# A change to a kernel

A Trainium2 kernel in raw Bass. Each change is traced through the code before it is run; then its result is given, and at the end why.

## The inputs

From the reference program:

~~~python
D_MODEL = 1024
BATCH = 1
SEQ = 1024
DEPTH = 1
D_MIX = D_MODEL
DIFF_WIDTH = D_MIX // 2
DIFF_HEADS = 4
DIFF_QK_DIM = 64
DIFF_V_DIM = DIFF_WIDTH // DIFF_HEADS
NSA_WIDTH = D_MIX - DIFF_WIDTH
NSA_HEADS = 8
NSA_HEAD_DIM = NSA_WIDTH // NSA_HEADS
NSA_KV_HEADS = 2
NSA_GROUP = NSA_HEADS // NSA_KV_HEADS
CMP_BLOCK = 32
CMP_STRIDE = 16
CMP_HIDDEN = 256
SEL_BLOCK = 64
SEL_TOPK = 8
N_LOCAL_BLOCKS = 2
FORCE_BONUS = 1000.0
WINDOW = 512
Q_BLOCK = 128
SEL_Q_BLOCK = 32
RMS_EPS = 1e-6
NEG_BIG = -1e30
COL_DIFF_Q = DIFF_HEADS * 2 * DIFF_QK_DIM
COL_DIFF_K = DIFF_HEADS * 2 * DIFF_QK_DIM
COL_DIFF_V = DIFF_WIDTH
COL_DIFF_Z = DIFF_WIDTH
COL_NSA_Q = NSA_WIDTH
COL_NSA_KV = 6 * NSA_KV_HEADS * NSA_HEAD_DIM
COL_NSA_Z = NSA_WIDTH
COL_NSA_GATE = 3 * NSA_HEADS
IN_COLS = COL_DIFF_Q + COL_DIFF_K + COL_DIFF_V + COL_DIFF_Z + COL_NSA_Q + COL_NSA_KV + COL_NSA_Z + COL_NSA_GATE
D_SSM = D_MODEL
SSM_HEAD_DIM = 64
SSM_HEADS = D_SSM // SSM_HEAD_DIM
SSM_GROUPS = 2
def setup_inputs(seed=0):
    out = dict(first_inputs(seed))
    for name, value in second_inputs(seed + 1).items():
        if name != "x":
            out[name + "_2"] = value
    return out
def setup_inputs(seed=0):
    import zlib
    import numpy as np
    out = dict(_drawn_inputs(seed))
    spreads = {}
    factors = {'norm_g': 2.929,
     'diff_q_norm_g': 5.6,
     'diff_k_norm_g': 7.11,
     'diff_lambda_q1': 64.0,
     'diff_lambda_k2': 3.408,
     'diff_subln_g': 17.455,
     'nsa_q_norm_g': 8.0,
     'nsa_k_norm_g': 8.0,
     'cmp_pos': 4.133,
     'cmp_b1': 8.0,
     'conv_b_2': 105.2,
     'd_skip_2': 200.0,
     'attn_sink_2': 62.125,
     'norm_mix_pre_2': 6.099,
     'a_log_2': 3.181,
     'ssm_norm_2': 29.694,
     'norm_mix_post_2': 22.71,
     'norm_mlp_pre_2': 22.489,
     'norm_mlp_post_2': 26.641}
    for name, (base, spread) in spreads.items():
        noise = np.random.default_rng([zlib.crc32(name.encode()), seed]).standard_normal(out[name].shape)
        drawn = base * np.exp(spread * noise) if base else spread * noise
        out[name] = __import__('jax').numpy.asarray(drawn.astype(out[name].dtype))
    for name, factor in factors.items():
        out[name] = (out[name] * factor).astype(out[name].dtype)
    return out
~~~

## The kernel

This version passes the check below. Parts that the changes do not touch are left out, as marked.

~~~python
import math
from contextlib import ExitStack
import concourse.bass as bass
from concourse import mybir
F32 = mybir.dt.float32
F32R = mybir.dt.float32r
BF16 = mybir.dt.bfloat16
I32 = mybir.dt.int32
ALU = mybir.AluOpType
ACT = mybir.ActivationFunctionType
AX_X = mybir.AxisListType.X
P = 128
SEQ = 1024
DM = 1024
NT = SEQ // P
KT = DM // P
EPS = 1e-6
MASKED = -1e30
# ... lines 19 to 24 left out
HD = 64
CMP_BLOCK, CMP_STRIDE, CMP_HIDDEN = 32, 16, 256
N_CMP = (SEQ - CMP_BLOCK) // CMP_STRIDE + 1
SEL_BLOCK = 64
N_SEL = SEQ // SEL_BLOCK
WINDOW = 512
# ... lines 31 to 33 left out
SSM_HEADS = 16
# ... lines 35 to 37 left out
ATT_HEADS = 16
ATT_KV = 4
WIN2 = 128
C_Z, C_XBC, C_DT, C_Q, C_K, C_V = 0, 1024, 2560, 2592, 3616, 3872
# ... lines 42 to 51 left out
    def at(self, name, kb, shape, dtype):
        self.n += 1
        return self.nc.alloc_sbuf_tensor_at(f"{name}_{self.n}", shape, dtype,
                                            offset=ARENA + CONST_KB * KB + int(kb * KB))
# ... lines 56 to 65 left out
class Chain:
    def __init__(self, eng, sem):
        self.eng, self.sem, self.n = eng, sem, 0
    def link(self, ins):
        ins.then_inc(self.sem, 1)
        self.n += 1
        self.eng.wait_ge(self.sem, self.n)
def f32(ap):
    return ap.bitcast(F32)
def constants_stage(nc, sem, mem, a, S):
    C = {}
# ... lines 77 to 79 left out
    mem.kept = mem.const_at
# ... lines 81 to 83 left out
    it = mem.at("it", 100, [P, SEQ], I32)
    itw = mem.at("itw", 105, [P, WINDOW + P], I32)
    one16 = mem.at("one16", 110, [N_SEL, SEQ], F32)
    pool_s, dve_s = sem("const_pool"), sem("const_dve")
    S["gain1"] = sem("gain1")
    with nc.Block() as block:
        @block.sync
        def _(sp):
            sp.dma_start(C["gain"][:], a["norm_g"][0].partition_broadcast(P)).then_inc(S["gain1"], 16)
        @block.gpsimd
        def _(pool):
            ch = Chain(pool, pool_s)
            nc.gpsimd.iota(it[:], pattern=[[1, SEQ]], base=-(SEQ - P), channel_multiplier=-1).then_inc(pool_s, 1)
            nc.gpsimd.iota(itw[:], pattern=[[1, WINDOW + P]], base=-WINDOW, channel_multiplier=-1).then_inc(pool_s, 1)
            ch.n = 2
            ch.link(nc.gpsimd.memset(C["ident"][:], 0.0))
            ch.link(nc.gpsimd.affine_select(out=C["ident"][:], in_=C["ident"][:], compare_op=ALU.not_equal,
                                            fill=1.0, base=0, pattern=[[-1, P]], channel_multiplier=1))
            ch.link(nc.gpsimd.memset(C["eps"][:], EPS))
            ch.link(nc.gpsimd.memset(one16[:], 1.0))
            ch.link(nc.gpsimd.affine_select(out=one16[:], in_=one16[:], compare_op=ALU.is_ge, fill=0.0,
                                            base=0, pattern=[[1, SEQ]], channel_multiplier=-SEL_BLOCK))
            ch.link(nc.gpsimd.affine_select(out=one16[:], in_=one16[:], compare_op=ALU.is_ge, fill=0.0,
                                            base=SEL_BLOCK - 1, pattern=[[-1, SEQ]], channel_multiplier=SEL_BLOCK))
            ch.link(nc.gpsimd.tensor_copy(C["blk1"][:], one16[:]))
            pool.wait_ge(dve_s, 2)
            ch.link(nc.gpsimd.affine_select(out=C["dist"][:], in_=C["dist"][:], compare_op=ALU.is_ge, fill=MASKED,
                                            base=SEQ - P, pattern=[[-1, SEQ]], channel_multiplier=1))
            ch.link(nc.gpsimd.affine_select(out=C["wdist"][:], in_=C["wdist"][:], compare_op=ALU.is_ge, fill=MASKED,
                                            base=WINDOW, pattern=[[-1, WINDOW + P]], channel_multiplier=1))
            ch.link(nc.gpsimd.affine_select(out=C["wdist"][:], in_=C["wdist"][:], compare_op=ALU.is_gt, fill=MASKED,
                                            base=0, pattern=[[1, WINDOW + P]], channel_multiplier=-1))
        @block.vector
        def _(dve):
            dve.wait_ge(pool_s, 2)
            nc.vector.tensor_copy(C["dist"][:], it[:]).then_inc(dve_s, 1)
# ... lines 120 to 126 stand in the diff
    with nc.Block() as block:
        if load:
            @block.sync
            def _(sp):
                load(sp)
        @block.vector
        def _(dve):
            ch = Chain(dve, dve_chain)
            def lo(t):
# ... lines 136 to 142 stand in the diff
                                            ALU.subtract).then_inc(lo_done, 1)
            for t in range(NT):
                if t >= 2:
                    dve.wait_ge(tr_ready, (t - 1) * halves)
                prep(dve, ch, t, rowbuf[t % 2]).then_inc(rows_ready, 1)
                if t >= 1:
# ... lines 149 to 151 left out
        def _(pe):
            for t in range(NT):
                pe.wait_ge(rows_ready, t + 1)
                for h in range(halves):
                    u = t * halves + h
                    if u >= 8:
                        pe.wait_ge(lo_done, u - 7)
                    for i in range(4):
                        k = 4 * h + i
                        last = nc.tensor.transpose(psum[u % 8][:, i * P:(i + 1) * P],
                                                   rowbuf[t % 2][:, k * P:(k + 1) * P], ident[:])
                    last.then_inc(tr_ready, 1)
        @block.scalar
        def _(act):
            if act_prep:
# ... lines 167 to 177 stand in the diff
        self.act, self.dve, self.frees, self.k_needs = act, dve, frees, k_needs
        self.n_acc = NT if rows else 2 * (ncols // P)
def gemm_stage(nc, sem, name, mem, ring_kb, jobs, psum, pool_jobs=None):
    RAW, RING = 3, 3
    raw = [mem.at(f"{name}raw{i}", ring_kb + 2 * i, [P, 512], F32) for i in range(RAW)]
# ... lines 183 to 187 left out
    act_out, dve_out = sem(name + "_act_out"), sem(name + "_dve_out")
# ... lines 189 to 200 left out
    table = {w: {} for w in ("act", "dve")}
# ... lines 202 to 217 left out
        def _(sp):
            for n, (j, k) in enumerate(steps):
                if n >= RAW:
                    sp.wait_ge(lo_ready, n - RAW + 1)
                for view, c0 in jobs[j].w:
                    src = view(k)
                    dst = c0(raw[n % RAW]) if callable(c0) else raw[n % RAW][:, c0:c0 + src.shape[1]]
                    sp.dma_start(dst, src).then_inc(w_in[n % RAW], 16)
        if pool_jobs:
            @block.gpsimd
            def _(pool):
                pool_jobs(pool, act_out, dve_out, table)
# ... lines 230 to 302 left out
class Take:
    def __init__(self, run, on=lambda a: True):
        self.run, self.on = run, on
def even(a):
    return a % 2 == 0
# ... lines 308 to 313 left out
def w_view(w, col, n):
    return lambda k: w[k * P:(k + 1) * P, col:col + n]
# ... lines 316 to 331 left out
    in_s, pool_s, dve_s, act_s = sem("p1_in"), sem("p1_pool"), sem("p1_dve"), sem("p1_act")
    with nc.Block() as block:
        @block.sync
        def _(sp):
            for n, i in names:
                sp.dma_start(raw[:, i, :], a[n][0].partition_broadcast(P)).then_inc(in_s, 16)
            for i in range(3):
                sp.dma_start(raw[:, 3 + i, :], a["nsa_k_norm_g"][0, i].partition_broadcast(P)).then_inc(in_s, 16)
            for i, n in enumerate(("q1", "k1", "q2", "k2")):
                sp.dma_start(raw[:, 6 + i, :], a["diff_lambda_" + n][0].partition_broadcast(P)).then_inc(in_s, 16)
            sp.dma_start(C["subln"][:], a["diff_subln_g"][0].partition_broadcast(P)).then_inc(in_s, 16)
# ... lines 343 to 389 left out
        def _(act):
            act.wait_ge(dve_s, 20)
            nc.scalar.activation(C["lam"][:, 2:4], C["lam"][:, 0:2], ACT.Exp).then_inc(act_s, 1)
# ... lines 393 to 407 left out
    col = [sum(i.nm for i in items[:n]) for n in range(len(items))]
    banks, bank_end = [], []
    for s, (t, n) in enumerate(seq):
        it = items[n]
        blocks = [(m, hl) for hl in range(2 if it.key else 1) for m in range(it.nm)]
# ... lines 413 to 416 left out
        it = items[seq[s][1]]
# ... lines 418 to 420 left out
        s, blocks = banks[b]
        t, n = seq[s]
        it = items[n]
# ... lines 424 to 449 left out
            def evacuate(s):
                for b in range(bank_end[s - 1] if s else 0, bank_end[s]):
                    if b % 2 == 0:
                        act.wait_ge(tr_ready, b + 1)
                        for cols, dst, k in dests(b):
                            nc.scalar.activation(dst, psum[b % 8][:, cols].rearrange("p (m q) -> p m q", m=k),
                                                 ACT.Copy).then_inc(act_ev, 1)
# ... lines 457 to 503 left out
            def evacuate(s):
                for b in range(bank_end[s - 1] if s else 0, bank_end[s]):
                    if b % 2 == 1:
                        dve.wait_ge(tr_ready, b + 1)
                        for cols, dst, k in dests(b):
                            nc.vector.tensor_copy(dst, psum[b % 8][:, cols].rearrange("p (m q) -> p m q", m=k))\
                                .then_inc(dve_ev, 1)
# ... lines 511 to 540 left out
    w2 = mem.at("cw2", 142, [P, 2, 2, HD], F32)
# ... lines 542 to 553 left out
    aev, dev, h_s, hid_s = sem("c_aev"), sem("c_dev"), sem("c_h"), sem("c_hid")
# ... lines 555 to 557 left out
        src = psum[t % 4][p0:p0 + 64, :].rearrange("p (x v q) -> p x v q", x=2, v=2)
# ... lines 559 to 571 left out
        def _(pool):
            for x in range(2):
                for j in range(2):
                    nc.gpsimd.memset(hid[x][j][:], 0.0).then_inc(zero_s, 1)
            nc.gpsimd.memset(vbd[:], 0.0).then_inc(zero_s, 1)
            nc.gpsimd.memset(ones[:], 1.0).then_inc(zero_s, 1)
# ... lines 578 to 695 left out
    s_ready, e_in, e_out, p_ready = sem("cm_s"), sem("cm_ein"), sem("cm_eout"), sem("cm_p")
    t_ready, pT_ready, o_ready, chain = sem("cm_t"), sem("cm_pT"), sem("cm_o"), sem("cm_chain")
    sel_ready, selt_ready, selt_done, o_done = sem("cm_sel"), sem("cm_selt"), sem("cm_seltd"), sem("cm_od")
    one = sem("cm_one")
    with nc.Block() as block:
        @block.gpsimd
        def _(pool):
            nc.gpsimd.memset(imp[:], 0.0).then_inc(one, 1)
# ... lines 704 to 722 left out
                    last = nc.tensor.transpose(psum[2][:, b * P:(b + 1) * P], p2[:, b, :], C["ident"][:])
# ... lines 724 to 742 left out
        def _(act):
            for t in range(NT):
                act.wait_ge(e_in, t + 1)
                nc.scalar.activation(sc[t % B][:], sc[t % B][:], ACT.Exp).then_inc(e_out, 1)
                act.wait_ge(t_ready, t + 1)
                nc.scalar.activation(pT[:], psum[2][:].rearrange("p (b q) -> p b q", b=4), ACT.Copy)\
                    .then_inc(pT_ready, 1)
# ... lines 750 to 811 left out
class Unit:
    def __init__(self, t, q, k_hi, k_lo, k0, table, scale, v, dv, sel, coef, out, add,
                 k1=None, sink=None, out_free=None, out_col=0):
        self.sink, self.out_free = sink, out_free
        self.out_col = out_col
        self.t, self.q, self.k_hi, self.k_lo, self.k0, self.table, self.scale = t, q, k_hi, k_lo, k0, table, scale
        self.v, self.dv, self.sel, self.coef, self.out, self.add = v, dv, sel, coef, out, add
        self.n = ((t + 1 if k1 is None else k1) - k0) * P
        self.kt = self.n // P
def attention_stage(nc, sem, name, mem, C, units, maps, psum2, psum, x_kb, pt_kb, stat_kb, store=None,
                    width=SEQ, slots=4, ahead=2, lag=1):
    XR = slots
    x = [mem.at(f"{name}x", x_kb + width / 256 * i, [P, width], F32) for i in range(XR)]
    pt = [mem.at(f"{name}pt", pt_kb + 2 * i, [P, 4, P], F32) for i in range(4)]
    st = mem.at(f"{name}st", stat_kb, [P, 16, 8], F32)
    s_ready, m_ready, e_ready = sem(name + "_s"), sem(name + "_m"), sem(name + "_e")
    p_ready, t_ready, aev, dev = sem(name + "_p"), sem(name + "_t"), sem(name + "_aev"), sem(name + "_dev")
    o_ready, o_done, chain = sem(name + "_o"), sem(name + "_od"), sem(name + "_chain")
# ... lines 830 to 840 left out
        two = units[s // maps].n > 512
# ... lines 842 to 845 left out
        user.update((m, s) for m in mine)
# ... lines 847 to 859 left out
    def evacuate(eng, c, copy, done):
        _, k, n = chunks[c]
        eng.wait_ge(t_ready, c + 1)
        if c >= 4:
            eng.wait_ge(o_ready, chunks[c - 4][0] + 1)
        copy(pt[c % 4][:, 0:n, :], psum[4 + c % 2][:, 0:n * P].rearrange("p (k q) -> p k q", k=n))\
            .then_inc(done, 1)
# ... lines 867 to 869 left out
            def _(sp):
                store(sp, o_done)
# ... lines 872 to 921 left out
            def copy(dst, src):
                return nc.scalar.activation(dst, src, ACT.Copy)
# ... lines 924 to 1008 left out
    rowbuf = [mem.at(f"{name}rb", kb + 4 * i, [P, DM], F32) for i in range(2)]
# ... lines 1010 to 1028 left out
    transposed_stage(nc, sem, name, C["ident"], DM, t_hi, t_lo, rowbuf, prep, psum, load=load, act_prep=act_prep)
# ... lines 1030 to 1049 left out
    psum = [big[:, 512 * i:512 * (i + 1)] for i in range(8)]
# ... lines 1051 to 1059 left out
    hT = [mem.at("hT", 89 + 32 * i, [P, KT, SEQ], F32R) for i in range(2)]
# ... lines 1061 to 1072 left out
    take_z, pool_jobs = silu_store(nc, "g1", sem, zst, {3: 0, 6: 512}, scr_z, None)
# ... lines 1074 to 1127 left out
    units = []
# ... lines 1129 to 1137 left out
    mT = [mem.at("mT", 89 + 32 * i, [P, KT, SEQ], F32R) for i in range(2)]
    zt = [mem.at("zt", 8 * i, [P, DM], F32) for i in range(2)]
    rowbuf = [mem.at("mrow", 73 + 4 * i, [P, DM], F32) for i in range(2)]
# ... lines 1141 to 1194 left out
def params2_stage(nc, sem, mem, a, C, x1_out):
    mem.const_at = mem.kept
# ... lines 1197 to 1211 left out
    in_s, pool_s, act_s, dve_s = sem("p2_in"), sem("p2_pool"), sem("p2_act"), sem("p2_dve")
    with nc.Block() as block:
# ... lines 1214 to 1227 left out
        def _(pool):
# ... lines 1229 to 1233 left out
            for name, fill in (("tri", 0.0), ("trineg", MASKED)):
                for d, sign in ((0, 1), (1, -1)):
                    ch.link(nc.gpsimd.affine_select(out=C[name][:, d, :], in_=C[name][:, d, :], compare_op=ALU.is_ge,
                                                    fill=fill, base=0, pattern=[[sign, P]], channel_multiplier=-sign))
            for d, row in ((0, P - 1), (1, 0)):
                ch.link(nc.gpsimd.affine_select(out=C["edge"][:, d, :], in_=C["edge"][:, d, :],
                                                compare_op=ALU.is_equal, fill=0.0, base=-row, pattern=[[0, P]],
                                                channel_multiplier=1))
            for half in range(2):
                ch.link(nc.gpsimd.affine_select(out=hot[:], in_=hot[:], compare_op=ALU.not_equal, fill=1.0,
                                                base=-SSM_HEADS * half, pattern=[[-1, SSM_HEADS], [0, P]],
                                                channel_multiplier=1))
        @block.scalar
        def _(act):
            act.wait_ge(in_s, 16 * 11)
            nc.scalar.activation(C["nA"][:], C["nA"][:], ACT.Exp).then_inc(act_s, 1)
        @block.vector
        def _(dve):
            dve.wait_ge(act_s, 1)
            nc.vector.tensor_scalar(C["nA"][:], C["nA"][:], -1.0, None, ALU.mult).then_inc(dve_s, 1)
            dve.wait_ge(pool_s, 12)
# ... lines 1255 to 1290 stand in the diff
    diag = mem.at("cdiag", kb + 12, [P, XBC_TILES - ND, CONV, P], F32)
    acc_s, acc_taken, chain = sem("cv_acc"), sem("cv_acc_taken"), sem("cv_chain")
    diag_s, pe_s, pe_taken = sem("cv_diag"), sem("cv_pe"), sem("cv_pe_taken")
    with nc.Block() as block:
        @block.vector
        def _(dve):
            nc.vector.memset(xraw[:, :, 0:2], 0.0).then_inc(chain, 1)
            nc.vector.memset(xraw[:, :, SEQ + 2:SEQ + 4], 0.0).then_inc(chain, 1)
            dve.wait_ge(chain, 2)
            n = 2
            for j0 in range(0, ND, 2):
# ... lines 1302 to 1360 left out
    aev, dev, cb = sem("sp_aev"), sem("sp_dev"), sem("sp_cb")
# ... lines 1362 to 1474 left out
    r_ready, e_ready, g_ready = sem("sd_r"), sem("sd_e"), sem("sd_g")
# ... lines 1476 to 1560 left out
    x_ready, s_ready, st_ready, o_ready, y_done, chain = (sem("ss_x"), sem("ss_s"), sem("ss_st"), sem("ss_o"),
                                                          sem("ss_y"), sem("ss_chain"))
# ... lines 1563 to 1629 left out
def post_stage(nc, sem, name, mem, C, rows, gain_dram, res_dram, out_dram, kb, stored, wait_stored=True):
    R = 4
# ... lines 1632 to 1635 left out
    sq_s, root_s, done, chain = sem(name + "_sq"), sem(name + "_root"), sem(name + "_done"), sem(name + "_chain")
    with nc.Block() as block:
        @block.sync
        def _(sp):
            sp.dma_start(C["gain2"][:], gain_dram.partition_broadcast(P)).then_inc(g_in, 16)
            for t in range(NT):
                if t >= R:
                    sp.wait_ge(done, t - R + 1)
                sp.dma_start(res[t % R][:], res_dram[t * P:(t + 1) * P, :]).then_inc(r_in[t % R], 16)
        @block.scalar
        def _(act):
            for t in range(NT):
                if t:
                    act.wait_ge(sq_s, t)
                nc.scalar.activation(junk[:], rows[:, t, :], ACT.Square, accum_out=stat[:, 0, t:t + 1]).then_inc(sq_s, 1)
# ... lines 1651 to 1653 left out
            for t in range(NT):
                act.wait_ge(done, t + 1)
                act.dma_start(out_dram[t * P:(t + 1) * P, :], rows[:, t, :]).then_inc(stored, 16)
# ... lines 1657 to 1659 left out
        def _(dve):
            ch = Chain(dve, chain)
            dve.wait_ge(root_s, 1)
            ch.link(nc.vector.reciprocal(stat[:, 2, :], stat[:, 1, :]))
            dve.wait_ge(g_in, 16)
            for t in range(NT):
                ch.link(nc.vector.scalar_tensor_tensor(out=rows[:, t, :], in0=rows[:, t, :],
                                                       scalar=stat[:, 2, t:t + 1], in1=C["gain2"][:],
# ... lines 1668 to 1674 stand in the diff
    none = lambda eng, t: None
# ... lines 1676 to 1688 stand in the diff
                                                                              ALU.mult), odd),
                   frees=lambda acc: "act" if even(acc) else "dve")
    k_views = [(lambda k: w[k * P:(k + 1) * P, C_K:C_K + 256].rearrange("p (g d) -> p g d", g=ATT_KV),
                lambda raw, c=c: raw[:, :].rearrange("p (g c d) -> p g c d", g=ATT_KV, c=2)[:, :, c, :])
               for c in range(2)]
    def v_act(e, ch, t, ps, _):
# ... lines 1695 to 1728 stand in the diff
    z_job = lambda j, col: Job(hT, KT, [(w_view(w, col, 512), 0)], 512, True, act=take_z(j), frees=lambda t: "act")
    gemm_stage(nc, sem, "g3", mem, 153,
               [cols_job(lambda j: xraw[:, j, 2:2 + SEQ], 4 * i, C_XBC + 512 * i, 1.0) for i in range(3)]
               + [z_job(3, C_Z), z_job(4, C_Z + 512)], psum, pool_jobs=pool_jobs)
    xT = mem.at("xT", 89, [P, XBC_TILES, SEQ], F32)
    conv_stage(nc, sem, mem, C, xraw, xT, [big[:, 1024 * i:1024 * (i + 1)] for i in range(4)], 137)
    y = mem.at("y", 0, [P, NT, DM], F32)
    Brow = mem.at("Brow", 32, [P, NT, 2 * STATE], F32)
    CBT = mem.at("CBT", 40, [P, NT, SSM_GROUPS, P], F32)
    X = mem.at("Xrow", 48, [P, NT, DM], F32)
    V = {"big": big}
# ... lines 1740 to 1742 left out
    scan_prep_stage(nc, sem, mem, C, dt_raw, xT, X, Brow, CBT, V, psum, 145)
    xskip = mem.at("xskip", 89, [P, NT, DM], F32)
    scan_diag_stage(nc, sem, mem, C, X, CBT, V, y, xskip, psum, 145)
    scan_state_stage(nc, sem, mem, C, X, Brow, xT, V, y, psum, 145, 161)
# ... lines 1747 to 1751 left out
    with nc.Block() as block:
        @block.sync
        def _(sp):
            sp.dma_start(C["gain"][:], a["ssm_norm_2"][0].partition_broadcast(P)).then_inc(g_in, 16)
            for t in range(NT):
                if t >= 4:
                    sp.wait_ge(gated, t - 3)
                sp.dma_start(zt[t % 4][:], scr_z[t * P:(t + 1) * P, :]).then_inc(z_in[t % 4], 16)
            sp.wait_ge(g_in, 16)
        @block.vector
        def _(dve):
            for t in range(NT):
                dve.wait_ge(z_in[t % 4], 16 * (t // 4 + 1))
                nc.vector.tensor_tensor(y[:, t, :], y[:, t, :], zt[t % 4][:], ALU.mult).then_inc(gated, 1)
        @block.scalar
        def _(act):
            for t in range(NT):
# ... lines 1769 to 1771 left out
                nc.scalar.activation(junk[:], y[:, t, :], ACT.Square, accum_out=stat[:, 0, t:t + 1]).then_inc(sq_s, 1)
            act.wait_ge(sq_s, NT)
            nc.scalar.activation(stat[:, 1, :], stat[:, 0, :], ACT.Sqrt, scale=1.0 / DM, bias=C["eps"][:])\
                .then_inc(root_s, 1)
    mT = [mem.at("m2T", 57 + 64 * i, [P, 2 * KT, SEQ], F32R) for i in range(2)]
    rowbuf = [mem.at("m2rb", 32 + 4 * i, [P, DM], F32) for i in range(2)]
    stat2 = mem.at("ystat2", 40, [P, NT], F32)
    cp = sem("yg_cp")
    with nc.Block() as block:
        @block.vector
        def _(dve):
            nc.vector.reciprocal(stat2[:], stat[:, 1, :]).then_inc(cp, 1)
# ... lines 1784 to 1799 stand in the diff
               [Job(mT, 2 * KT, [(w_view(wo, c * 512, 512), 0)], 512, True,
                    **copy_rows(nc, lambda t, c=c: mix[:, t, c * 512:(c + 1) * 512])) for c in range(2)], psum)
    x2_out = sem("x2_out", pool_dma=True)
    post_stage(nc, sem, "p3", mem, C, mix, a["norm_mix_post_2"][0], x1_dram, x2_dram, 60, x2_out, wait_stored=False)
    end_part(nc, used)
    hT = [mem.at("h3T", 57 + 32 * i, [P, KT, SEQ], F32R) for i in range(2)]
# ... lines 1806 to 1809 left out
    def gain_loaded(eng, t):
        if t == 0:
            eng.wait_ge(g_in2, 16)
    norm_transposed(nc, sem, "n3", mem, C, lambda t: mix[:, t, :], hT[0], hT[1], psum, 121, load_gain, gain_loaded)
# ... lines 1814 to 1819 left out
    def up_job(g, half):
# ... lines 1821 to 1823 left out
        def run_act(act, ch, acc, ps, ctx):
            j, act_out, dve_out, table = ctx
            i = first + acc
            if i >= 3:
                pj, pa = (j, acc - 3) if acc >= 3 else (up_jobs[up_jobs.index(j) - 1], acc + 5)
                act.wait_ge(dve_out, table["dve"][pj, pa])
# ... lines 1830 to 1843 left out
        rows = wd[g * 1024:(g + 1) * 1024, :]
# ... lines 1845 to 1859 left out
    post_stage(nc, sem, "p4", mem, C, yo, a["norm_mlp_post_2"][0], x2_dram, out[0], 60, S["out"])
def semaphores(nc, used):
    def sem(name, pool_dma=False):
        s = nc.alloc_semaphore(name)
        if not pool_dma:
            used.append(s)
        return s
    return sem
def end_part(nc, used):
    with nc.Block() as block:
        @block.sync
        def _(sp):
            for s in used:
                sp.sem_clear(s)
    for s in used:
        nc.release_semaphore(s)
    used.clear()
def build(nc, a, out):
    mem = Mem(nc)
    S = {}
    used = []
    S["out"] = nc.alloc_semaphore("out_stored")
    sem = semaphores(nc, used)
    with ExitStack() as ctx:
        big_t = ctx.enter_context(nc.psum_tensor("banks", [P, 4096], F32))
# ... lines 1885 to 1897 stand in the diff
        "d_skip_2", "ssm_norm_2", "attn_sink_2", "w_out_2", "norm_mix_post_2", "norm_mlp_pre_2", "w_up_2",
        "w_down_2", "norm_mlp_post_2"]
def kernel(**inputs):
    import numpy as _np
    import concourse.bacc as _bacc
# ... lines 1903 to 1913 left out
~~~

## The check

Each version is built for the chip and then run in the instruction-level simulator with its race detector on. The run must end, and the outputs must be finite and agree with the reference within bounds. A version can fail by a data race, a semaphore race, a deadlock, NaN or inf, wrong values, a read of memory that it has not written, or a refusal by the build. The simulator fills memory that was never written with NaN and refuses most reads of bytes that still belong to an earlier tile.

## Change 1, to the kernel above

~~~diff
--- before.py
+++ after.py
@@ -120,7 +120,7 @@
             nc.vector.tensor_copy(C["wdist"][:], itw[:]).then_inc(dve_s, 1)
     return C
 def transposed_stage(nc, sem, name, ident, n_cols, t_hi, t_lo, rowbuf, prep, psum, load=None, act_prep=None,
-                     k0=0):
+                     act_after=None, pool_work=None):
     halves = n_cols // 512
     rows_ready, tr_ready = sem(name + "_rows"), sem(name + "_tr")
     hi_done, lo_done, dve_chain = sem(name + "_hi"), sem(name + "_lo"), sem(name + "_chain")
@@ -136,7 +136,7 @@
                 for h in range(halves):
                     u = t * halves + h
                     dve.wait_ge(hi_done, u + 1)
-                    k = k0 + 4 * h
+                    k = 4 * h
                     nc.vector.tensor_tensor(t_lo[:, k:k + 4, t * P:(t + 1) * P],
                                             psum[u % 8][:].rearrange("p (k q) -> p k q", k=4),
                                             f32(t_hi[:, k:k + 4, t * P:(t + 1) * P]),
@@ -167,11 +167,17 @@
                 act_prep(act)
             for u in range(NT * halves):
                 t, h = divmod(u, halves)
-                k = k0 + 4 * h
+                k = 4 * h
                 act.wait_ge(tr_ready, u + 1)
                 nc.scalar.activation(t_hi[:, k:k + 4, t * P:(t + 1) * P],
                                      psum[u % 8][:].rearrange("p (k q) -> p k q", k=4),
                                      ACT.Copy).then_inc(hi_done, 1)
+                if act_after and h == halves - 1:
+                    act_after(act, t)
+        if pool_work:
+            @block.gpsimd
+            def _(pool):
+                pool_work(pool)
 class Job:
     def __init__(self, A, nk, w, ncols, rows, act=None, dve=None, frees=None, k_needs=None):
         self.A, self.nk, self.w, self.ncols, self.rows = A, nk, w, ncols, rows
@@ -1255,36 +1261,256 @@
             nc.vector.tensor_copy(C["hot"][:], hot[:]).then_inc(dve_s, 1)
             nc.vector.tensor_copy(C["identr"][:], C["ident"][:]).then_inc(dve_s, 1)
             nc.vector.tensor_copy(C["trinegr"][:], C["trineg"][:]).then_inc(dve_s, 1)
-def window2_tables(nc, sem, mem, kb, tmp_kb):
+def slope2(h):
+    return 2.0 ** (-8.0 * (h + 1) / ATT_HEADS)
+def window2_tables(nc, sem, mem, tab_kb, small_kb, tmp_kb):
     n = 3 * P
-    tab = mem.at("wtab", kb, [P, ATT_HEADS, n], F32)
+    T = {"tab": mem.at("wtab", tab_kb, [P, n], BF16), "nsink": mem.at("wnsink", small_kb, [P, ATT_HEADS], F32),
+         "qscale": mem.at("wqscale", small_kb + 0.0625, [P, ATT_HEADS // 2], F32)}
     ramp = mem.at("wramp", tmp_kb, [P, n], I32)
-    base = mem.at("wbase", tmp_kb + 2, [P, n], F32)
-    neg = mem.at("wneg", tmp_kb + 4, [P, n], F32)
-    pool_s, dve_s = sem("wt_pool"), sem("wt_dve")
+    base = mem.at("wbase", tmp_kb + 1.5, [P, n], F32)
+    neg = mem.at("wneg", tmp_kb + 3, [P, n], F32)
+    T["ready"] = sem("wt_chain")
+    def build(pool, sink):
+        ch = Chain(pool, T["ready"])
+        for j in range(ATT_HEADS // 2):
+            for half in range(2):
+                ch.link(nc.gpsimd.memset(T["qscale"][64 * half:64 * half + 64, j:j + 1],
+                                         0.125 / slope2(2 * j + half)))
+        ch.link(nc.gpsimd.iota(ramp[:], pattern=[[1, n]], base=-P, channel_multiplier=-1))
+        ch.link(nc.gpsimd.tensor_copy(base[:], ramp[:]))
+        ch.link(nc.gpsimd.tensor_scalar(neg[:], base[:], -1.0, None, ALU.mult))
+        ch.link(nc.gpsimd.affine_select(out=base[:], in_=base[:], compare_op=ALU.is_ge, fill=0.0,
+                                        base=P, pattern=[[-1, n]], channel_multiplier=1))
+        ch.link(nc.gpsimd.affine_select(out=neg[:], in_=neg[:], compare_op=ALU.is_ge, fill=0.0,
+                                        base=-P, pattern=[[1, n]], channel_multiplier=-1))
+        ch.link(nc.gpsimd.tensor_tensor(base[:], base[:], neg[:], ALU.add))
+        ch.link(nc.gpsimd.affine_select(out=base[:], in_=base[:], compare_op=ALU.is_ge, fill=MASKED,
+                                        base=0, pattern=[[1, n]], channel_multiplier=-1))
+        ch.link(nc.gpsimd.affine_select(out=base[:], in_=base[:], compare_op=ALU.is_ge, fill=MASKED,
+                                        base=2 * P, pattern=[[-1, n]], channel_multiplier=1))
+        ch.link(nc.gpsimd.tensor_copy(T["tab"][:], base[:]))
+        ch.link(nc.gpsimd.tensor_scalar(T["nsink"][:], sink, -1.0, None, ALU.mult))
+    T["build"] = build
+    return T
+def window2_stage(nc, sem, mem, ident, qT, k_hi, k_lo, v2, T, q_kb, x_kb, pt_kb, y_kb, st_kb, psum, scr_yT):
+    X, AHEAD, LAG, PT, Y, R = 12, 2, 2, 4, 4, 8
+    G = ATT_HEADS // 4
+    NG = NT * G
+    tab, nsink = T["tab"], T["nsink"]
+    qs = [mem.at("w2qs", q_kb + 8 * i, [P, ATT_HEADS, P], F32R) for i in range(2)]
+    x = [mem.at("w2x", x_kb + 1.5 * i, [P, 3 * P], F32) for i in range(X)]
+    pt = [mem.at("w2pt", pt_kb + 2 * i, [P, 4, P], F32) for i in range(PT)]
+    yt = [mem.at("w2yt", y_kb + i, [P, 2, P], F32) for i in range(Y)]
+    low = mem.at("w2low", st_kb, [P, R, 4], F32)
+    tot = mem.at("w2tot", st_kb + 0.125, [P, R, 4], F32)
+    sk = mem.at("w2sk", st_kb + 0.25, [P, R, 2, 4], F32)
+    q_hi, q_lo = sem("w2_qhi"), sem("w2_qlo")
+    s_ready, m_ready, e_ready, p_ready = sem("w2_s"), sem("w2_m"), sem("w2_e"), sem("w2_p")
+    d_ready, k_ready, sum_ready = sem("w2_d"), sem("w2_k"), sem("w2_sum")
+    t_ready, aev, dev, v_ready = sem("w2_t"), sem("w2_aev"), sem("w2_dev"), sem("w2_v")
+    o_act, o_dve = sem("w2_oact"), sem("w2_odve")
+    y_st = [sem(f"w2_yst{i}") for i in range(Y)]
+    def keys(w):
+        t = w // G
+        return max(0, t - 1), min(NT, t + 2)
+    def width(w):
+        k0, k1 = keys(w)
+        return (k1 - k0) * P
+    blocks = [(w, k) for w in range(NG) for k in range(*keys(w))]
+    end = [sum(width(v) // P for v in range(w + 1)) for w in range(NG)]
+    def of_group(w):
+        return range(end[w - 1] if w else 0, end[w])
+    def on_act(c):
+        return c % 3 == 0
+    def taken(c):
+        return sum(1 for b in range(c + 1) if on_act(b) == on_act(c))
+    def wait_copied(eng, c):
+        eng.wait_ge(aev if on_act(c) else dev, taken(c))
+    def evacuate(eng, c, copy, done):
+        eng.wait_ge(t_ready, c + 1)
+        if c >= PT:
+            eng.wait_ge(v_ready, c - PT + 1)
+        copy(pt[c % PT][:], psum[4 + c % 2][:].rearrange("p (h q) -> p h q", h=4)).then_inc(done, 1)
+    def half(h, other=0):
+        at = 64 * ((h + other) % 2)
+        return slice(at, at + 64)
+    def out_place(w, odd_heads):
+        rows = slice(64 * odd_heads, 64 * odd_heads + 64)
+        return yt[w % Y][rows, :, :], \
+            psum[6 + w % 2][half(w), :].rearrange("p (i c q) -> p i c q", c=2, q=P)[:, :, odd_heads, :]
     with nc.Block() as block:
+        @block.sync
+        def _(sp):
+            for w in range(NG):
+                t, g = divmod(w, G)
+                sp.wait_ge(o_act, w + 1)
+                sp.wait_ge(o_dve, w + 1)
+                sp.dma_start(scr_yT[:, 2 * g:2 * g + 2, t * P:(t + 1) * P], yt[w % Y][:]).then_inc(y_st[w % Y], 16)
+            for i in range(Y):
+                sp.wait_ge(y_st[i], 16 * NG // Y)
+        @block.tensor
+        def _(pe):
+            def score(w, i):
+                t, g = divmod(w, G)
+                u = 4 * w + i
+                k0, k1 = keys(w)
+                cols = slice(k0 * P, k1 * P)
+                if g == 0 and i == 0:
+                    pe.wait_ge(q_lo, 2 * (t + 1))
+                if u >= 4:
+                    pe.wait_ge(m_ready, u - 3)
+                out = psum[i][:, 0:width(w)]
+                nc.tensor.matmul(out, qs[t % 2][:, 4 * g + i, :], k_hi[:, g, cols], start=True, stop=False)
+                nc.tensor.matmul(out, qs[t % 2][:, 4 * g + i, :], k_lo[:, g, cols], start=False, stop=True)\
+                    .then_inc(s_ready, 1)
+            def transposes(c):
+                w, k = blocks[c]
+                j = k - keys(w)[0]
+                if j == 0:
+                    pe.wait_ge(p_ready, 4 * w + 4)
+                if c >= 2:
+                    wait_copied(pe, c - 2)
+                for i in range(4):
+                    last = nc.tensor.transpose(psum[4 + c % 2][:, i * P:(i + 1) * P],
+                                               x[(4 * w + i) % X][:, j * P:(j + 1) * P], ident[:])
+                last.then_inc(t_ready, 1)
+            def values(c):
+                w, k = blocks[c]
+                k0, k1 = keys(w)
+                wait_copied(pe, c)
+                if k == k0 and w >= 2:
+                    pe.wait_ge(o_act, w - 1)
+                    pe.wait_ge(o_dve, w - 1)
+                nc.tensor.matmul(psum[6 + w % 2][:, :],
+                                 v2[:, k, w % G // 2 * 2 * HD:(w % G // 2 + 1) * 2 * HD],
+                                 pt[c % PT][:].rearrange("p h q -> p (h q)"),
+                                 start=(k == k0), stop=(k == k1 - 1)).then_inc(v_ready, 1)
+            for w in range(AHEAD):
+                for i in range(4):
+                    score(w, i)
+            for w in range(NG):
+                todo = list(of_group(w))
+                for i in range(4):
+                    if w + AHEAD < NG:
+                        score(w + AHEAD, i)
+                    if i >= 1 and i <= len(todo):
+                        c = todo[i - 1]
+                        transposes(c)
+                        if c >= LAG:
+                            values(c - LAG)
+            for c in range(end[-1] - LAG, end[-1]):
+                values(c)
+        @block.scalar
+        def _(act):
+            def queries_hi(t):
+                if t >= 2:
+                    act.wait_ge(s_ready, ATT_HEADS * (t - 1))
+                for h in range(2):
+                    nc.scalar.activation(qs[t % 2][half(h), h:ATT_HEADS:2, :], qT[half(h), :, t * P:(t + 1) * P],
+                                         ACT.Copy).then_inc(q_hi, 1)
+            def exponent(w, i):
+                u = 4 * w + i
+                act.wait_ge(m_ready, u + 1)
+                if i == 0 and w >= R:
+                    act.wait_ge(p_ready, 4 * (w - R) + 4)
+                nc.scalar.activation(x[u % X][:, 0:width(w)], x[u % X][:, 0:width(w)], ACT.Exp, scale=-1.0,
+                                     bias=low[:, w % R, i:i + 1], accum_out=tot[:, w % R, i:i + 1])\
+                    .then_inc(e_ready, 1)
+                if i == 3:
+                    act.wait_ge(d_ready, w + 1)
+                    nc.scalar.activation(sk[:, w % R, 1, :], sk[:, w % R, 0, :], ACT.Exp).then_inc(k_ready, 1)
+            def output(w):
+                act.wait_ge(v_ready, end[w])
+                if w >= Y:
+                    act.wait_ge(y_st[w % Y], 16 * (w // Y))
+                nc.scalar.activation(*out_place(w, 0), ACT.Copy).then_inc(o_act, 1)
+            queries_hi(0)
+            for w in range(AHEAD):
+                for i in range(4):
+                    exponent(w, i)
+            for w in range(NG):
+                if w % G == 0 and w // G + 1 < NT:
+                    queries_hi(w // G + 1)
+                todo = list(of_group(w))
+                for i in range(4):
+                    if w + AHEAD < NG:
+                        exponent(w + AHEAD, i)
+                    if i >= 1 and i <= len(todo) and on_act(todo[i - 1]):
+                        evacuate(act, todo[i - 1], lambda d, s: nc.scalar.activation(d, s, ACT.Copy), aev)
+                    if i == 3 and w >= 1:
+                        output(w - 1)
+            output(NG - 1)
         @block.gpsimd
         def _(pool):
-            nc.gpsimd.iota(ramp[:], pattern=[[1, n]], base=-P, channel_multiplier=-1).then_inc(pool_s, 1)
-            ch = Chain(pool, pool_s)
-            ch.n = 1
-            pool.wait_ge(dve_s, 3)
-            ch.link(nc.gpsimd.affine_select(out=base[:], in_=base[:], compare_op=ALU.is_ge, fill=MASKED,
-                                            base=0, pattern=[[1, n]], channel_multiplier=-1))
-            ch.link(nc.gpsimd.affine_select(out=base[:], in_=base[:], compare_op=ALU.is_ge, fill=MASKED,
-                                            base=2 * P, pattern=[[-1, n]], channel_multiplier=1))
+            def queries_lo(t):
+                pool.wait_ge(q_hi, 2 * t + 2)
+                for h in range(2):
+                    nc.gpsimd.tensor_tensor(qs[t % 2][half(h, 1), h:ATT_HEADS:2, :], qT[half(h), :, t * P:(t + 1) * P],
+                                            f32(qs[t % 2][half(h), h:ATT_HEADS:2, :]), ALU.subtract).then_inc(q_lo, 1)
+            for w in range(NG):
+                if w % G == 0 and w // G + 1 < NT:
+                    queries_lo(w // G + 1)
+                pool.wait_ge(sum_ready, 2 * w + 2)
+                for i in range(4):
+                    u = 4 * w + i
+                    nc.gpsimd.tensor_scalar(x[u % X][:, 0:width(w)], x[u % X][:, 0:width(w)], tot[:, w % R, i:i + 1],
+                                            None, ALU.mult).then_inc(p_ready, 1)
         @block.vector
         def _(dve):
-            ch = Chain(dve, dve_s)
-            dve.wait_ge(pool_s, 1)
-            ch.link(nc.vector.tensor_copy(base[:], ramp[:]))
-            ch.link(nc.vector.tensor_scalar(neg[:], base[:], -1.0, None, ALU.mult))
-            ch.link(nc.vector.tensor_tensor(base[:], base[:], neg[:], ALU.min))
-            dve.wait_ge(pool_s, 3)
-            for h in range(ATT_HEADS):
-                nc.vector.tensor_scalar(tab[:, h, :], base[:], 2.0 ** (-8.0 * (h + 1) / ATT_HEADS), None,
-                                        ALU.mult).then_inc(dve_s, 1)
-    return tab
+            def bias_max(w, i):
+                t, g = divmod(w, G)
+                u = 4 * w + i
+                k0, k1 = keys(w)
+                dve.wait_ge(s_ready, u + 1)
+                if u >= X and i == 0:
+                    dve.wait_ge(t_ready, end[w - X // 4])
+                if w >= R and i == 0:
+                    dve.wait_ge(e_ready, 4 * (w - R) + 4)
+                nc.vector.tensor_tensor_reduce(out=x[u % X][:, 0:width(w)], in0=psum[i][:, 0:width(w)],
+                                               in1=tab[:, (k0 - t + 1) * P:(k1 - t + 1) * P],
+                                               scale=-slope2(4 * g + i), scalar=nsink[:, 4 * g + i:4 * g + i + 1],
+                                               op0=ALU.add, op1=ALU.min,
+                                               accum_out=low[:, w % R, i:i + 1]).then_inc(m_ready, 1)
+                if i == 3:
+                    dve.wait_ge(m_ready, u + 1)
+                    if w >= R:
+                        dve.wait_ge(k_ready, w - R + 1)
+                    nc.vector.tensor_tensor(sk[:, w % R, 0, :], low[:, w % R, :], nsink[:, 4 * g:4 * g + 4],
+                                            ALU.subtract).then_inc(d_ready, 1)
+            def sums(w):
+                dve.wait_ge(k_ready, w + 1)
+                dve.wait_ge(e_ready, 4 * w + 4)
+                nc.vector.tensor_tensor(tot[:, w % R, :], tot[:, w % R, :], sk[:, w % R, 1, :], ALU.add)\
+                    .then_inc(sum_ready, 1)
+                dve.wait_ge(sum_ready, 2 * w + 1)
+                nc.vector.reciprocal(tot[:, w % R, :], tot[:, w % R, :]).then_inc(sum_ready, 1)
+            def output(w):
+                dve.wait_ge(v_ready, end[w])
+                if w >= Y:
+                    dve.wait_ge(y_st[w % Y], 16 * (w // Y))
+                nc.vector.tensor_copy(*out_place(w, 1)).then_inc(o_dve, 1)
+            dve.wait_ge(q_hi, 2)
+            for h in range(2):
+                nc.vector.tensor_tensor(qs[0][half(h, 1), h:ATT_HEADS:2, :], qT[half(h), :, 0:P],
+                                        f32(qs[0][half(h), h:ATT_HEADS:2, :]), ALU.subtract).then_inc(q_lo, 1)
+            for w in range(AHEAD):
+                for i in range(4):
+                    bias_max(w, i)
+                    if w >= 1 and i == 1:
+                        sums(w - 1)
+            for w in range(NG):
+                todo = list(of_group(w))
+                for i in range(4):
+                    if w + AHEAD < NG:
+                        bias_max(w + AHEAD, i)
+                    if i == 1 and w + AHEAD - 1 < NG:
+                        sums(w + AHEAD - 1)
+                    if i >= 1 and i <= len(todo) and not on_act(todo[i - 1]):
+                        evacuate(dve, todo[i - 1], nc.vector.tensor_copy, dev)
+                    if i == 3 and w >= 1:
+                        output(w - 1)
+            output(NG - 1)
 def conv_stage(nc, sem, mem, C, xraw, xT, psum2, kb):
     ND = 7
     acc = [mem.at("cacc", kb + 4 * i, [P, SEQ], F32) for i in range(3)]
@@ -1668,7 +1894,7 @@
                                                        op0=ALU.mult, op1=ALU.mult))
                 dve.wait_ge(r_in[t % R], 16 * (t // R + 1))
                 nc.vector.tensor_tensor(rows[:, t, :], rows[:, t, :], res[t % R][:], ALU.add).then_inc(done, 1)
-def second_block(nc, sem, mem, a, C, S, big, x1, x1_dram, scr_z, scr_y, x2_dram, out, used):
+def second_block(nc, sem, mem, a, C, S, big, x1, x1_dram, scr_z, scr_yT, x2_dram, out, used):
     psum = [big[:, 512 * i:512 * (i + 1)] for i in range(8)]
     params2_stage(nc, sem, mem, a, C, S["x1_out"])
     hT = [mem.at("h2T", 89 + 32 * i, [P, KT, SEQ], F32R) for i in range(2)]
@@ -1676,13 +1902,33 @@
     norm_transposed(nc, sem, "n2", mem, C, lambda t: x1[:, t, :], hT[0], hT[1], psum, 57, None, none)
     w = a["w_in_2"][0]
     qT = mem.at("q2T", 0, [P, ATT_HEADS // 2, SEQ], F32)
-    kT = mem.at("k2T", 32, [P, ATT_KV, SEQ], F32)
-    v2 = mem.at("v2", 48, [P, NT, ATT_KV * HD], F32)
-    dt_raw = mem.at("dt_raw", 184, [P, NT, 2 * SSM_HEADS], F32)
-    def cols_job(dst, j0, col, scale, wv=None):
+    kT = [mem.at("k2T", 32 + 16 * i, [P, ATT_KV, SEQ], F32R) for i in range(2)]
+    v2 = mem.at("v2", 64, [P, NT, ATT_KV * HD], F32)
+    dt_raw = mem.at("dt_raw", 88, [P, NT, 2 * SSM_HEADS], F32)
+    T = window2_tables(nc, sem, mem, 183, 183.75, 171)
+    qscale = T["qscale"]
+    def q_place(acc, j0):
+        return qT[:, j0 + acc // 2, (acc % 2) * 512:(acc % 2 + 1) * 512]
+    def q_job(j0, col):
+        def q_act(act, ch, acc, ps, _):
+            act.wait_ge(T["ready"], ATT_HEADS)
+            return nc.scalar.activation(q_place(acc, j0), ps[:, :], ACT.Copy,
+                                        scale=qscale[:, j0 + acc // 2:j0 + acc // 2 + 1])
+        def q_dve(dve, ch, acc, ps, _):
+            dve.wait_ge(T["ready"], ATT_HEADS)
+            return nc.vector.tensor_scalar(q_place(acc, j0), ps[:, :], qscale[:, j0 + acc // 2:j0 + acc // 2 + 1],
+                                           None, ALU.mult)
+        return Job(hT, KT, [(w_view(w, col, 512), 0)], 512, False,
+                   act=Take(q_act, even), dve=Take(q_dve, odd),
+                   frees=lambda acc: "act" if even(acc) else "dve")
+    def k_place(i, acc):
+        return kT[i][:, acc // 2, (acc % 2) * 512:(acc % 2 + 1) * 512]
+    def k_lo(e, ch, acc, ps, _):
+        return nc.vector.tensor_tensor(k_place(1, acc), ps[:, :], f32(k_place(0, acc)), ALU.subtract)
+    def cols_job(dst, j0, col, scale):
         def place(acc):
             return dst(j0 + acc // 2)[:, (acc % 2) * 512:(acc % 2 + 1) * 512]
-        return Job(hT, KT, wv or [(w_view(w, col, 512), 0)], 512, False,
+        return Job(hT, KT, [(w_view(w, col, 512), 0)], 512, False,
                    act=Take(lambda e, ch, acc, ps, _: nc.scalar.activation(place(acc), ps[:, :], ACT.Copy, scale=scale),
                             even),
                    dve=Take(lambda e, ch, acc, ps, _: nc.vector.tensor_scalar(place(acc), ps[:, :], scale, None,
@@ -1695,34 +1941,14 @@
         ch.link(nc.scalar.activation(v2[:, t, :], ps[:, 0:256], ACT.Copy))
         return nc.scalar.activation(dt_raw[:, t, :], ps[:, 256:288], ACT.Copy)
     gemm_stage(nc, sem, "g2", mem, 153,
-               [cols_job(lambda j: qT[:, j, :], 0, C_Q, 0.125), cols_job(lambda j: qT[:, j, :], 4, C_Q + 512, 0.125),
-                cols_job(lambda j: kT[:, j, :], 0, None, 1.0, k_views),
+               [q_job(0, C_Q), q_job(4, C_Q + 512),
+                Job(hT, KT, k_views, 512, False,
+                    act=Take(lambda e, ch, acc, ps, _: nc.scalar.activation(k_place(0, acc), ps[:, :], ACT.Copy)),
+                    dve=Take(k_lo), frees=lambda acc: "dve"),
                 Job(hT, KT, [(w_view(w, C_V, 256), 0), (w_view(w, C_DT, 32), 256)], 288, True, act=Take(v_act),
-                    frees=lambda t: "act")], psum)
-    tab = window2_tables(nc, sem, mem, 56, 153)
-    yt = [mem.at("yt", 171 + 4 * i, [P, DM], F32) for i in range(2)]
-    y_st = [sem(f"y_st{i}") for i in range(2)]
-    def free(t, h):
-        return (lambda dve: dve.wait_ge(y_st[t % 2], 16 * (t // 2))) if h == 0 and t >= 2 else None
-    units = []
-    for t in range(NT):
-        k0, k1 = max(0, t - 1), min(NT, t + 2)
-        for h in range(ATT_HEADS):
-            half = slice(64 * (h % 2), 64 * (h % 2) + 64)
-            units.append(Unit(t, lambda i, h=h, t=t, half=half: qT[half, h // 2, t * P:(t + 1) * P],
-                              lambda i, keys, h=h, half=half: kT[half, h // 4, keys], None, k0,
-                              tab[:, h, (k0 - t + 1) * P:(k1 - t + 1) * P], 1.0,
-                              lambda k, h=h: v2[:, k, (h // 8) * 2 * HD:(h // 8 + 1) * 2 * HD], 2 * HD, None, None,
-                              yt[t % 2][:, h * HD:(h + 1) * HD], False, k1=k1, sink=C["sink"][:, h:h + 1],
-                              out_free=free(t, h), out_col=h // 4 % 2 * HD))
-    def store(sp, o_done):
-        for t in range(NT):
-            sp.wait_ge(o_done, ATT_HEADS * (t + 1))
-            sp.dma_start(scr_y[t * P:(t + 1) * P, :], yt[t % 2][:]).then_inc(y_st[t % 2], 16)
-        for i in range(2):
-            sp.wait_ge(y_st[i], 16 * NT // 2)
-    attention_stage(nc, sem, "w2", mem, C, units, 1, [big[:, 0:1024], big[:, 1024:2048]], psum, 80, 153, 167,
-                    store=store, width=3 * P, slots=6, ahead=4, lag=2)
+                    frees=lambda t: "act")], psum,
+               pool_jobs=lambda pool, act_out, dve_out, table: T["build"](pool, C["sink"][:]))
+    window2_stage(nc, sem, mem, C["ident"], qT, kT[0], kT[1], v2, T, 72, 153, 171, 179, 184, psum, scr_yT)
     xraw = mem.at("xraw", 0, [P, XBC_TILES, SEQ + 4], F32)
     zst = [mem.at("z2st", 171 + 2 * i, [P, 512], F32) for i in range(4)]
     take_z, pool_jobs = silu_store(nc, "g3", sem, zst, {3: 0, 4: 512}, scr_z, None)
@@ -1784,16 +2010,24 @@
     def prep_y(dve, ch, t, row):
         return nc.vector.scalar_tensor_tensor(out=row[:], in0=y[:, t, :], scalar=stat2[:, t:t + 1], in1=C["gain"][:],
                                               op0=ALU.mult, op1=ALU.mult)
-    transposed_stage(nc, sem, "m2", C["ident"], DM, mT[0], mT[1], rowbuf, prep_y, psum)
-    yl = [mem.at("yl", 4 * i, [P, DM], F32) for i in range(NT)]
-    y_in = [sem(f"yl_in{t}") for t in range(NT)]
+    YL = 4
+    yl = [mem.at("yl", 41 + 4 * i, [P, SEQ], F32) for i in range(YL)]
+    y_in, yl_hi, yl_lo = [sem(f"yl_in{i}") for i in range(YL)], sem("yl_hi"), sem("yl_lo")
     def load_y(sp):
-        for t in range(NT):
-            sp.dma_start(yl[t][:], scr_y[t * P:(t + 1) * P, :]).then_inc(y_in[t], 16)
-    def prep_a(dve, ch, t, row):
-        dve.wait_ge(y_in[t], 16)
-        return nc.vector.tensor_copy(row[:], yl[t][:])
-    transposed_stage(nc, sem, "m3", C["ident"], DM, mT[0], mT[1], rowbuf, prep_a, psum, load=load_y, k0=KT)
+        for k in range(KT):
+            if k >= YL:
+                sp.wait_ge(yl_lo, k - YL + 1)
+            sp.dma_start(yl[k % YL][:], scr_yT[:, k, :]).then_inc(y_in[k % YL], 16)
+    def y_high(act, k):
+        act.wait_ge(y_in[k % YL], 16 * (k // YL + 1))
+        nc.scalar.activation(mT[0][:, KT + k, :], yl[k % YL][:], ACT.Copy).then_inc(yl_hi, 1)
+    def y_low(pool):
+        for k in range(KT):
+            pool.wait_ge(yl_hi, k + 1)
+            nc.gpsimd.tensor_tensor(mT[1][:, KT + k, :], yl[k % YL][:], f32(mT[0][:, KT + k, :]),
+                                    ALU.subtract).then_inc(yl_lo, 1)
+    transposed_stage(nc, sem, "m2", C["ident"], DM, mT[0], mT[1], rowbuf, prep_y, psum, load=load_y, act_after=y_high,
+                     pool_work=y_low)
     mix = mem.at("mix", 18, [P, NT, DM], F32)
     wo = a["w_out_2"][0]
     gemm_stage(nc, sem, "g4", mem, 0,
@@ -1885,13 +2119,13 @@
         big = big_t[:, :]
         x1_dram = nc.dram_tensor("x1_scratch", (SEQ, DM), F32, kind="Internal").ap()
         scr_z = nc.dram_tensor("z_scratch", (SEQ, DM), F32, kind="Internal").ap()
-        scr_y = nc.dram_tensor("y_scratch", (SEQ, DM), F32, kind="Internal").ap()
+        scr_yT = nc.dram_tensor("yT_scratch", (P, KT, SEQ), F32, kind="Internal").ap()
         x2_dram = nc.dram_tensor("x2_scratch", (SEQ, DM), F32, kind="Internal").ap()
         C = constants_stage(nc, sem, mem, a, S)
         params1_stage(nc, sem, mem, a, C)
         x1 = first_block(nc, sem, mem, a, C, S, big, x1_dram, scr_z)
         end_part(nc, used)
-        second_block(nc, sem, mem, a, C, S, big, x1, x1_dram, scr_z, scr_y, x2_dram, out, used)
+        second_block(nc, sem, mem, a, C, S, big, x1, x1_dram, scr_z, scr_yT, x2_dram, out, used)
 _INS = ["x", "norm_g", "w_in", "diff_q_norm_g", "diff_k_norm_g", "diff_lambda_q1", "diff_lambda_k1",
         "diff_lambda_q2", "diff_lambda_k2", "diff_subln_g", "nsa_q_norm_g", "nsa_k_norm_g", "cmp_pos", "cmp_w1",
         "cmp_b1", "cmp_w2", "w_out", "norm_mix_pre_2", "w_in_2", "conv_w_2", "conv_b_2", "dt_bias_2", "a_log_2",
~~~

### Trace

1. Hunks in order.
- `transposed_stage`: `k0` goes; hooks `act_after` (ScalarE) and `pool_work` (GpSimd) come in.
- `window2_tables`: `tab` becomes one bf16 `[P, 384]` tile at 183; `nsink` at 183.75, `qscale` at 183.8125; scratch `ramp`, `base`, `neg` at 171, 172.5, 174; all built on GpSimd, chained on `wt_chain`.
- `window2_stage`, new: `qs` at 72 and 80, twelve `x` from 153, `pt` 171 to 179, `yt` 179 to 183, `low`, `tot`, `sk` from 184; banks 0-3 scores, 4-5 transposes, 6-7 values; new semaphores `w2_*`.
- `second_block`: `kT` split into high and low at 32 and 48, `v2` at 64, `dt_raw` at 88, `q_job`, `k_lo`, tables as `pool_jobs` of g2.
- Stage m3 removed; `yl` ring at 41 to 57, semaphores `y_in`, `yl_hi`, `yl_lo`.
- `build`: `scr_yT` of shape (P, KT, SEQ).

2. SBUF layout of the window stage. Offsets are in KB. `qT` 0-32, `kT` 32-64, `v2` 64-72, `qs` 72-88 (16·128·4 = 8192 bytes each), `dt_raw` 88-89 (8·32·4 = 1024 bytes), `hT` from 89. `x` runs 153 to 153 + 12·1.5 = 171. `tab` holds 384·2 = 768 bytes, so 183 to 183.75. `nsink` holds 64 bytes, to 183.8125; `qscale` holds 32 bytes, to 183.84375. Do `tab`, `nsink` and `qscale` overlap the window tiles? `yt` ends at 183 and `low` starts at 184. `low` and `tot` are 128 bytes each and `sk` is 256 bytes, ending at 184.5. The old `dt_raw` ended at 185, so the top does not grow. These tiles are disjoint.

3. `dt_raw` moved to 88 and is read by `scan_prep_stage`. Does a later tile cover it first? `xraw` at 0 has XBC_TILES rows; the columns 1024 to 2560 give 12 tiles, 12·1028·4 = 49344 bytes. `Xrow` runs 48 to 80, `xT` starts at 89. `V` is allocated in lines 1740 to 1742, which are left out, so its place is not known here. The ring size of g2 beyond `raw` is also left out; the scratch at 171 matches the offset that `z2st` uses beside g3's ring at 153.

4. Table build on GpSimd. Sixteen memsets bring `wt_chain` to 16, and `q_act` and `q_dve` wait `T["ready"] >= ATT_HEADS`, so `qscale` is complete. The memsets start at partitions 0 and 64. `base[p, c] = c − 128 − p`. The first select keeps `128 − c + p >= 0`, the non-positive side; the second keeps the negated positive side. Their sum is −|d|, and at d = 0 both give 0. The masks keep `c − p >= 0` and `256 − c + p >= 0`. Integers up to 128 are exact in bf16. Each instruction is linked by `ch.link`, which supplies the wait that the Trainium skill, "GPSIMD Engine Reference", requires between Pool instructions that read what another core wrote.

5. Softmax arithmetic. `q` carries 0.125/slope. `bias_max` writes `x = −slope·(s + tab)`, which is −(logit), and `low = min(min x, −sink)`. `exponent` forms exp(−x + low) = exp(logit − max). `sk[0] = low − nsink = sink − max`. `sums` adds exp of it and inverts. The formula is the sink softmax. Whether `scalar` seeds the accumulator in this way, the Trainium skill does not say.

6. `queries_hi(t)` on ScalarE. For h = 0, `half(0)` is 0:64, and the copy goes from `qT[0:64]` to `qs[0:64, 0:16:2]`. For h = 1, partitions 64:128 feed the odd heads. Shapes are [64, 8, 128] on both sides. For t ≥ 2 the wait `s_ready >= 16(t − 1)` covers the scores of tile t − 2, the last readers of that slot. At t = 7 this is 96, the count after tile 5.

7. The low part of the queries. On VectorE for tile 0:
`nc.vector.tensor_tensor(qs[0][half(h, 1), ...], qT[half(h), :, 0:P], f32(qs[0][half(h), ...]), ALU.subtract)`.
For h = 0 both inputs start at partition 0 and the output at 64; for h = 1 both start at 64 and the output at 0. Are differing start partitions refused? The Trainium skill, "VectorE: DVE Perf Modes", says the compiler back end compares the start partitions of the SBUF inputs of `tensor_tensor` and refuses when they differ. The inputs agree, so that check is met, and the instruction is not the two-quadrant kind that can hang. `queries_lo` issues the same form on GpSimd for tiles 1 to 7, writing to partitions other than those it reads; whether the build allows that on GpSimd, the Trainium skill does not say. This stays open. The waits hold: `q_hi >= 2t + 2` before it, and `q_lo >= 2(t + 1)` before `score`. Can GpSimd's increments meet PE's wait for 2? `queries_lo(1)` needs `q_hi >= 4`, issued after `exponent(0, ·)`, which follow scores that already passed `q_lo >= 2`.

8. Score banks. `score` writes `psum[i]` after `m_ready >= u − 3`, the reduce of unit u − 4 on the same bank. `k_hi[:, g]` holds the keys twice over 128 partitions through `k_views`, so high plus low of q meet each part of k. Width is at most 384 columns, inside one bank.

9. Reuse of `x`. At w = 3, `bias_max` waits `t_ready >= end[0] = 2`, the transposes of group 0 that read slots 0 to 3. At w = 31 it waits `end[28]`. GpSimd's scaling of that group precedes those transposes through `p_ready >= 4w + 4`. `tot` is rewritten at w ≥ 8 after `p_ready >= 4(w − 8) + 4`; `low` after `e_ready`; `sk[0]` after `k_ready`. `sk[1]` is rewritten after `d_ready >= w + 1`, and VectorE's `sums(w − 8)` is covered by `p_ready` behind `sum_ready`.

10. Banks 4 to 7. `transposes(c)` waits for the copy of c − 2; `evacuate` waits `v_ready >= c − 3` for the `pt` slot. Bank 6 + w % 2 is read by both `output` functions: ScalarE `out_place(w, 0)` and VectorE `out_place(w, 1)` both read `psum[6 + w % 2][half(w), :]`. For w = 0 that is bank 6, partitions 0:64, columns c = 0 against c = 1. Does anything order the two reads? Each waits only `v_ready >= end[w]` and `y_st`. Neither waits on `o_act` or `o_dve`. At w = 0 both become ready at `v_ready = 2`, at slot i = 3 of iteration 1. Before it, ScalarE copies block 3 (t_ready 4) and VectorE block 2; no wait links the two outputs. The Trainium skill, "PSUM — Partial Sum Buffer", states that two engines on one bank and quadrant collide, ScalarE read against VectorE read included, and at disjoint columns too. These two reads share bank and quadrants with no order between them, for all 32 groups: a PSUM bank conflict.

11. Deadlock. With `LAG = 2`, values of group w − 1 finish at c − 2 in iteration w, at i = 1 and 2, before `output(w − 1)` at i = 3. `values` for the first block of w waits on outputs of w − 2, done an iteration earlier. `score(w + 2, 0)` of tile 1 falls in iteration 2, after `queries_lo(1)` in iteration 0. No cycle appears.

12. The `yl` ring. `yl` spans 41 to 57, between `ystat2` at 40 and `mT` at 57. Loads wait `yl_lo >= k − 3`; `y_high` waits 16·(k // 4 + 1); NT equals KT, so all eight rows are copied. The stores to `scr_yT` are all awaited by `y_st[i] >= 128`. Head order 4g + 2i + c gives row 2g + i, half c, matching the columns.

13. Weighing. The open build question of step 7 would come first if it bit, but no stated rule refuses it. The unordered reads of bank 6 in step 10 exist on every schedule, from the first group on, and precede any fault in later stages or values. The forecast is a failure by PSUM bank conflict.

Verdict before the run: it fails with a data race (chance of passing: 22 in 100).

### Result

The version failed with a data race.

~~~text
RaceCondition: Serialization hazard (Pool instruction with Q7 core 0 reading SBUF partitions 64-79 then Pool instruction with Q7 core 4 reading SBUF partitions 64-79): the earlier instruction is Pool instruction #163 and engine Pool is only synchronized with Pool instructions through #161 when the current instruction issues; two Q7 cores both reading, or both writing, the same 16 SBUF partitions at the same time can corrupt data and hang the Pool engine (seen on trn2 hardware). Make the Pool engine wait for the earlier instruction's completion before it issues the current one.
Earlier instruction:
I-16052 :  PL TensorTensor out=[dt.float32r@w2qs_172_14277_set+128:[[2048, 64], [256, 8], [1, 128]]] in=[dt.float32@q2T_151_12966_set+524416:[[8192, 64], [1024, 8], [1, 128]], dt.float32@w2qs_172_14277_set+131200:[[2048, 64], [256, 8], [1, 128]]] op=AluOpType.subtract  update:S[w2_qlo]++1
Current instruction:
I-16054 :  PL TensorScalarPtr wait:S[w2_sum]>=2 out=[dt.float32@w2x_173_14278_set:[[384, 128], [1, 256]]] in=[dt.float32@w2x_173_14278_set:[[384, 128], [1, 256]], dt.float32@w2tot_194_14299_set:[[32, 128], [1, 1]]] op0=AluOpType.mult reverse0=False op1=AluOpType.bypass reverse1=False apply_transpose=False is_tensor_scalar_addr=False is_scalar_tensor_tensor=False is_tensor_tensor_scan=False negate_second_output=False  update:S[w2_p]++1
~~~

## Trying a fix

In `queries_lo(1)`, the `h = 1` subtract (#163) reads `qT` and `qs` from partition 64, so its Q7 core 0 reads 64-79. Group 0's `tensor_scalar` on `x` starts at partition 0, so core 4 reads 64-79. `sum_ready >= 2` comes from VectorE and proves nothing of #163; Pool is synchronized through #161 only. The new `queries_lo` set this off for tiles 1 to 7. A repair must wait for both subtracts after the loop: `q_lo` is then 2 + 2t. The reverse order is covered: `q_hi` follows a ScalarE evacuation of group w - 1, whose transposes waited for `p_ready >= 4w`. The subtracts of one pair use the same cores per partition. Step 10's unordered reads of banks 6 and 7 are a second fault: VectorE must wait for `o_act`.

~~~diff
--- before.py
+++ after.py
@@ -1449,4 +1449,5 @@
                     nc.gpsimd.tensor_tensor(qs[t % 2][half(h, 1), h:ATT_HEADS:2, :], qT[half(h), :, t * P:(t + 1) * P],
                                             f32(qs[t % 2][half(h), h:ATT_HEADS:2, :]), ALU.subtract).then_inc(q_lo, 1)
+                pool.wait_ge(q_lo, 2 * t + 2)
             for w in range(NG):
                 if w % G == 0 and w // G + 1 < NT:
@@ -1490,4 +1491,5 @@
                 if w >= Y:
                     dve.wait_ge(y_st[w % Y], 16 * (w // Y))
+                dve.wait_ge(o_act, w + 1)
                 nc.vector.tensor_copy(*out_place(w, 1)).then_inc(o_dve, 1)
             dve.wait_ge(q_hi, 2)
~~~

Pool passes `q_lo >= 2t + 2` only when both subtracts of tile t are complete, since VectorE's two increments precede tile 1's. The `o_act >= w + 1` wait orders the two reads of each value bank. ScalarE's path to `output(w)` needs only VectorE work issued before VectorE's own `output(w)`, so no cycle appears. Left-out allocations around `dt_raw` at 88 and the seeding of the reduction remain untested, but a pass is more likely than not. Chance of passing: 80 in 100.

The patched version passed the check.

The pass confirms that waiting for both subtracts of `queries_lo` before the first scaling clears the reported hazard. It neither tests the `o_act` hunk alone nor shows that the missing order between the outputs would have been reported, and the patched version was not run on a chip. The patch cures the fault. It gives up the overlap of the subtracts with the scaling, and of the two output copies of a group.

## Why change 1 failed

The deciding rule, that two cores must not both read, or both write, the same 16 partitions at once, comes from the message. The Trainium skill, "GPSIMD Engine Reference", states that consecutive Pool instructions are no barrier between cores, so program order did not keep the scaling behind the subtract. The message reports corruption and hangs on trn2; no chip run of this kernel is shown. Before the change, the selects of `window2_tables` started at partition 0 and were linked by `Chain`.

The trace in hindsight. The failure was forecast, but for another cause. Step 10 decided it, on ScalarE and VectorE reading bank 6 unordered. That conflict stood in the code, but the run never reported it. Step 13 went wrong in naming it as the fault that the run would report. The GpSimd hazard comes earlier, because group 0's scaling precedes its transposes through `p_ready >= 4`.

Step 7 found the partition shift in `queries_lo`, asked whether the build allows it and checked the waits on `q_hi` and `q_lo`, but never checked the next GpSimd instruction. The result settles that doubt: the build accepted the form. Step 3 rested on left-out lines, and step 5 left the seeding by `scalar` open. The patched version touches neither place and passes, which speaks for both in the simulator only.

To carry over. When an operand of one GpSimd compute instruction starts on another partition than an operand of a GpSimd instruction before or after it, count the cores from each start. Where two different cores would both read, or both write, the same 16 partitions, a wait or an explicit drain must cover the completion of the earlier instruction, even where the two share no bytes.
